# A change to a kernel

A Trainium2 kernel in raw Bass. Each change is traced through the code before it is run; then its result is given, and at the end why.

## The inputs

From the reference program:

~~~python
D_MODEL = 1024
BATCH = 1
SEQ = 512
DEPTH = 2
N_MIXERS = 4
HEAD_DIM = 64
ROPE_THETA = 10000.0
NORM_EPS = 1e-6
PLE_DIM = 256
Q_BLOCK = 128
NEG_INF = -1e30
DIFF_HEADS = D_MODEL // (2 * HEAD_DIM)
DIFF_VDIM = 2 * HEAD_DIM
DIFF_IN = 4 * DIFF_HEADS * HEAD_DIM + DIFF_HEADS * DIFF_VDIM
DIFF_OUT = DIFF_HEADS * DIFF_VDIM
DIFF_LAMBDA_STD = 0.1
NSA_HEADS = D_MODEL // HEAD_DIM
NSA_GROUPS = 4
NSA_CMP_LEN = 32
NSA_CMP_STRIDE = 16
NSA_CMP_HIDDEN = 128
NSA_SLC_BLOCK = 64
NSA_TOPN = 16
NSA_N_LOCAL = 2
NSA_WINDOW = 512
NSA_Q_CHUNK = 16
NSA_FORCE_BONUS = 1e4
NSA_IN = NSA_HEADS * HEAD_DIM + 6 * NSA_GROUPS * HEAD_DIM + 3 * NSA_HEADS
NSA_OUT = NSA_HEADS * HEAD_DIM
MOBA_HEADS = D_MODEL // HEAD_DIM
MOBA_BLOCK = 256
MOBA_TOPK = 3
MOBA_Q_CHUNK = 8
MOBA_IN = 3 * MOBA_HEADS * HEAD_DIM
MOBA_OUT = MOBA_HEADS * HEAD_DIM
DIL_PATTERNS = ((128, 1), (512, 4), (2048, 16))
DIL_HEADS = 8
DIL_Q_BLOCK = 64
DIL_IN = len(DIL_PATTERNS) * 3 * DIL_HEADS * HEAD_DIM
~~~

The reference program's inputs, by name, type and shape:

~~~text
x: float32 [1, 512, 1024]
p: float32 [2, 1, 512, 256]
positions: int32 [1, 512]
norm_gains: float32 [2, 4, 1024]
ple_norm_g: float32 [2, 1024]
ple_gate_w: float32 [2, 1024, 1024]
ple_proj_w: float32 [2, 256, 1024]
ffn_w_up: float32 [2, 1024, 5632]
ffn_conv_w: float32 [2, 3, 5632]
ffn_conv_b: float32 [2, 5632]
ffn_w_down: float32 [2, 2816, 1024]
diff_w_in: float32 [1, 1024, 3072]
diff_w_out: float32 [1, 1024, 1024]
diff_lam_q1: float32 [1, 64]
diff_lam_k1: float32 [1, 64]
diff_lam_q2: float32 [1, 64]
diff_lam_k2: float32 [1, 64]
diff_subln_g: float32 [1, 128]
nsa_w_in: float32 [1, 1024, 2608]
nsa_w_out: float32 [1, 1024, 1024]
nsa_ck_pos: float32 [1, 32, 64]
nsa_ck_w1: float32 [1, 32, 64, 128]
nsa_ck_w2: float32 [1, 128, 64]
nsa_cv_pos: float32 [1, 32, 64]
nsa_cv_w1: float32 [1, 32, 64, 128]
nsa_cv_w2: float32 [1, 128, 64]
moba_w_in: float32 [0, 1024, 3072]
moba_w_out: float32 [0, 1024, 1024]
dil_w_in: float32 [0, 1024, 4608]
dil_w_out: float32 [0, 512, 1024]
~~~

## The kernel

This version passes the check below. Parts that the changes do not touch are left out, as marked.

~~~python
from contextlib import ExitStack, contextmanager
import math
import numpy as np
import concourse.bass as bass
import concourse.mybir as mybir
F32 = mybir.dt.float32
F32R = mybir.dt.float32r
BF16 = mybir.dt.bfloat16
I32 = mybir.dt.int32
ALU = mybir.AluOpType
ACT = mybir.ActivationFunctionType
AX = mybir.AxisListType
P = 128
SEQ = 512
D = 1024
TT = SEQ // P
KT = D // P
HEAD = 64
HALF = D // 2
# ... lines 20 to 32 left out
N_CMP = (SEQ - CMP_LEN) // CMP_STRIDE + 1
# ... lines 34 to 38 left out
RING = 4
RAW = 2
PLAN, _at = {}, 0
for _name, _n in (("v", 8), ("qk", 2 * DIFF_HEADS), ("out0", 8), ("up0", 2 * FT), ("down0", FT),
# ... lines 43 to 45 left out
    PLAN[_name] = _at
# ... lines 47 to 59 left out
        self.engine, self.sem, self.base, self.n = engine, sem, 0, 0
# ... lines 61 to 70 left out
        before = self.base + self.n
# ... lines 72 to 76 left out
def trunk(nc, x_in, w_in, const_in, gain_in, conv_in, subln_in, lam_in, pos_in, pT_in, w1_in,
          cpos_in, w2_in, out):
    ctx = ExitStack()
    with ctx:
# ... lines 81 to 83 left out
        nT_hi = sb("nT_hi", [P, KT, SEQ], F32R)
        nT_lo = sb("nT_lo", [P, KT, SEQ], F32R)
        w_raw = [sb(f"w_raw{i}", [P, D]) for i in range(RAW)]
        w_hi = [sb(f"w_hi{i}", [P, D], F32R) for i in range(RING)]
        w_lo = [sb(f"w_lo{i}", [P, D], F32R) for i in range(RING)]
        cosT = sb("cosT", [P, SEQ])
        sinT = sb("sinT", [P, SEQ])
# ... lines 91 to 107 left out
        y0 = sb("y0", [P, TT, HALF])
# ... lines 109 to 115 left out
        def overlay(*parts):
            with ExitStack() as on:
                return [sb(*part, on=on) for part in parts]
        const, pos_i, ang, turn, xn0, red, lam_v, lam_p = overlay(
            ("const", [P, C_ALL], F32), ("pos_i", [P, SEQ], I32), ("ang", [P, SEQ], F32),
            ("turn", [P, SEQ], F32), ("xn0", [P, TT, D], F32), ("red", [P, SEQ], F32), ("lam_v", [P, 4, HEAD], F32), ("lam_p", [P, 2, HEAD], F32))
        (V, oT0_hi, oT0_lo, qT0, qT1, kT0, kT1, sh, t1, t2, q_sh, q_t1, pr, amix, pT, o_raw, o_nrm, o_sq) = overlay(
            ("V", [P, TT, D], F32), ("oT0_hi", [P, KT, SEQ], F32R), ("oT0_lo", [P, KT, SEQ], F32R),
            ("qT0", [P, SEQ], F32), ("qT1", [P, SEQ], F32), ("kT0", [P, SEQ], F32), ("kT1", [P, SEQ], F32),
            ("sh", [P, SEQ], F32), ("t1", [P, SEQ], F32), ("t2", [P, SEQ], F32),
            ("q_sh", [P, SEQ], F32), ("q_t1", [P, SEQ], F32),
            ("pr", [P, 2, 2, SEQ], F32), ("amix", [P, 2, SEQ], F32), ("pT", [P, 2, SEQ], F32),
            ("o_raw", [P, TT, P], F32), ("o_nrm", [P, TT, P], F32), ("o_sq", [P, TT, P], F32))
        qT, kT = [qT0, qT1], [kT0, kT1]
        hT_hi, hT_lo = overlay(("hT_hi", [P, FT, SEQ], F32R), ("hT_lo", [P, FT, SEQ], F32R))
        pe_raw, pe_hi, pe_lo, sg = overlay(
            ("pe_raw", [P, 2, SEQ], F32), ("pe_hi", [P, 2, SEQ], F32R), ("pe_lo", [P, 2, SEQ], F32R),
            ("sg", [P, TT, HALF], F32))
        keep1 = [("oT1_hi", [P, KT, SEQ], F32R), ("oT1_lo", [P, KT, SEQ], F32R),
                 ("kcmp", [P, GROUPS, N_PAD], F32), ("kc", [P, GROUPS, 2, N_PAD], F32R), ("Vblk", [P, GROUPS, GHEADS * HEAD], F32),
                 ("gates", [P, TT, 3 * D // HEAD], F32)]
        (oT1_hi, oT1_lo, kcmp, kc, Vblk, gates, w1k, w1v, KR, VR, hid_k, hid_v, w2, cbias, gT, ksh, kt1, kt2) = overlay(
            *keep1, ("w1k", [P, CMP_LEN // 2, CMP_HIDDEN], F32), ("w1v", [P, CMP_LEN // 2, CMP_HIDDEN], F32),
            ("KR", [P, GROUPS + 1, SEQ], F32), ("VR", [P, GROUPS + 1, SEQ], F32),
            ("hid_k", [P, GROUPS, N_PAD], F32), ("hid_v", [P, GROUPS, N_PAD], F32),
            ("w2", [P, 2, HEAD], F32), ("cbias", [P, 2], F32), ("gT", [P, SEQ], F32),
            ("ksh", [HEAD, SEQ], F32), ("kt1", [HEAD, SEQ], F32), ("kt2", [HEAD, SEQ], F32))
        (_, _, _, _, _, _, cm, Vg, vT, Kh, Kl, Q0, Q1, Q2, Q3, gp, gpT, sc, pc, pcT, oc,
         og) = overlay(
            *[("again_" + n, s, d) for n, s, d in keep1],
            ("cm", [P, 2, TT * N_PAD], F32),
            ("Vg", [P, TT, P + HEAD], F32), ("vT", [P, SEQ], F32),
            ("Kh", [P, 2, SEQ], F32R), ("Kl", [P, 2, SEQ], F32R),
            ("Q0", [P, SEQ], F32R), ("Q1", [P, SEQ], F32R), ("Q2", [P, SEQ], F32R), ("Q3", [P, SEQ], F32R),
            ("gp", [P, 2, 2, SEQ], F32), ("gpT", [P, 2, 2, SEQ], F32),
            ("sc", [P, TT, GHEADS, N_PAD], F32), ("pc", [P, TT, GHEADS, N_PAD], F32),
            ("pcT", [P, TT, P], F32), ("oc", [P, TT, GHEADS, HEAD], F32),
            ("og", [P, TT, P], F32))
        Q = [Q0, Q1, Q2, Q3]
        gsh, gt1 = xn[:, 0:SEQ], xn[:, SEQ:2 * SEQ]
        rot = [y0[:, 2, :], y0[:, 3, :], vT[:, :]]
        opair = y0
        banks_a = ctx.enter_context(nc.psum_tensor("banks_a", [P, 4, 512], F32))
        banks_b = ctx.enter_context(nc.psum_tensor("banks_b", [P, 4, 512], F32))
        A, B = [banks_a[:, n, :] for n in range(4)], [banks_b[:, n, :] for n in range(4)]
        names = """
        x_in0 x_in1 x_in2 x_in3 consts_in gain_in gpost_in conv_in lamv_in pos_in sub_in
        w_in0 w_in1 w_hi_done w_lo_done units_done tile_done
        consts_ready rope_in rope_tab lam_sum lam_exp lam_ready
        std_done xn_done xT_done nhi_done nlo_done x_updated
        y0_done ystd_done v_done
        qhalf_done qrope_done krope_done scores_done negmax_done probs_done mix_done mixT_done ovar_done orinv_done pT_done pv_done
        oraw_done onrm_done oT_done oThi_done oTlo_done
        aff_done gateconv_done conv_done gelu_done h_done hhi_done hlo_done
        ple_in pehi_done pelo_done sig_done xhalf_done
        cmpw_in kr_done shifted_done gsig_done gatesT_done hid_done gelc_done kv_done kvc_done kchi_done kclo_done pad_ready cm_in
        groupkv_done ghi_done glo_done gkx_done vT_done vTt_done vg_done
        csc_done cexp_in cexp_done cp_done cpT_done cpTc_done coc_done oc_done
        gscores_done gnegmax_done gprobs_done gT_done gpTa_done gpTv_done gpv_done
        oread_done opair_done goT_done goThi_done goTlo_done
        out_done chain_act chain_dve chain_pool
        """.split()
        S = {n: ctx.enter_context(nc.semaphore(n)) for n in names}
        block = ctx.enter_context(nc.Block())
        def tok(t):
            return slice(t * P, (t + 1) * P)
# ... lines 182 to 188 stand in the diff
        def _(sp):
            for t in range(TT):
                sp.dma_start(x[:, t, :], x_in[:, t, :]).then_inc(S[f"x_in{t}"], 16)
                if t < RAW:
                    sp.dma_start(w_raw[t][:, :], w_in[t, :, :]).then_inc(S[f"w_in{t}"], 16)
            with sp.Fori(1, UNITS // RAW) as i:
                for r in range(RAW):
                    sp.wait_ge(S["w_lo_done"], i * RAW + (r + 1 - RAW))
                    sp.dma_start(w_raw[r][:, :], w_in[bass.ds(i * RAW + r, 1), :, :].rearrange("a p n -> (a p) n"))\
                        .then_inc(S[f"w_in{r}"], 16)
            for u in range(UNITS // RAW * RAW, UNITS):
                sp.wait_ge(S["w_lo_done"], u + 1 - RAW)
                sp.dma_start(w_raw[u % RAW][:, :], w_in[u, :, :]).then_inc(S[f"w_in{u % RAW}"], 16)
            for t in range(TT):
                sp.wait_ge(S["x_updated"], 4 * (3 * LAYERS - 1) + t + 1)
                sp.dma_start(out[:, t, :], x[:, t, :]).then_inc(S["out_done"], 16)
            sp.wait_ge(S["out_done"], 16 * TT)
        @block.gpsimd
        def _(pool):
            chain = Chain(pool, S["chain_pool"])
            link = chain.link
            for n, c in enumerate((-0.5, 1.5)):
                link(pool.memset(coef[:, n, :], c))
            def low(k, slot, u1):
                pool.wait_ge(S["w_hi_done"], u1)
                pool.tensor_tensor(w_lo[slot][:, :], w_raw[k % RAW][:, :], w_hi[slot][:, :].bitcast(F32),
                                   ALU.subtract).then_inc(S["w_lo_done"], 1)
            def lows(start, end):
                whole = (end - start) // RING
                with pool.Fori(0, whole) as i:
                    for k in range(RING):
                        low(start + k, (start + k) % RING, start + i * RING + (k + 1))
                for u in range(start + whole * RING, end):
                    low(u, u % RING, u + 1)
            def o_normed(h):
                pool.wait_ge(S["ovar_done"], h + 1)
                v, e, y = osum[:, 0, :], osum[:, 1, :], osum[:, 2, :]
                link(pool.tensor_tensor(v, v, coef[:, 0, :], ALU.mult))
                for n in range(NEWTON):
# ... lines 228 to 242 left out
            ahead = PLAN["qk"] + RING + 4
            lows(0, ahead)
            with chain.loop(0, (DIFF_HEADS - 2) // 2, 2 * (4 * NEWTON + 1)) as i:
                for p in range(2):
                    o_normed(2 * i + p)
                    query_rope(2 * i + (p + 2), p)
                    for k in range(2):
                        u = ahead + 2 * p + k
                        low(u, u % RING, u + 4 * i + 1)
# ... lines 252 to 255 left out
        def _(act):
# ... lines 257 to 261 left out
            def w_high(u, i=0, per=0):
                if u >= UNITS:
                    return
                if u >= RING:
                    act.wait_ge(S["units_done"], u + 1 - RING + per * i)
                act.wait_ge(S[f"w_in{u % RAW}"], 16 * (u // RAW + 1) + 16 * (per // RAW) * i)
                act.activation(w_hi[u % RING][:, :], w_raw[u % RAW][:, :], ACT.Copy).then_inc(S["w_hi_done"], 1)
# ... lines 269 to 276 left out
            def nT_high(q, t):
                for b, bank in enumerate(xT_banks(q, t)):
                    act.wait_ge(S["xT_done"], 8 * q + 2 * t + b + 1)
                    signal(act.activation(nT_hi[:, 4 * b:4 * b + 4, tok(t)],
                                          bank.rearrange("p (k n) -> p k n", k=4), ACT.Copy),
                           "nhi_done", 8 * q + 2 * t + b + 1)
            def gains(q, r):
                if q:
                    act.wait_ge(S["nlo_done"], 8 * q)
                act.dma_start(g_pre[:, :], gain_in[GAINS * (q // 3) + 2 * (q % 3), :, :]).then_inc(S["gain_in"], 16)
                if r is not None:
                    act.dma_start(g_post[:, :], gain_in[GAINS * (r // 2) + 1 + 2 * (r % 2), :, :])\
                        .then_inc(S["gpost_in"], 16)
            def output_norm(r, phase, name, n, q, asked=0):
                U = PLAN[name]
                for k in range(asked, n // 2):
                    w_high(U + k + RING)
                for t in range(TT):
                    act.wait_ge(S["y0_done"], 4 * r + t + 1)
                    link(act.activation(junk[:, 0:HALF], y0[:, t, :], ACT.Square, accum_out=yss[:, 0, t:t + 1]))
                    link(act.activation(yst[:, 0, t:t + 1], yss[:, 0, t:t + 1], ACT.Identity, bias=eps[:, :],
                                        scale=1.0 / D))
                for k in range(n // 2, n - 4):
                    w_high(U + k + RING)
                def y_std(t):
                    if t < TT - 1:
                        act.wait_ge(S["tile_done"], 3 * phase + t + 1)
                    else:
                        act.wait_ge(S["units_done"], U + n)
                    link(act.activation(junk[:, 0:HALF], A[t][:, :], ACT.Square, accum_out=yss[:, 1, t:t + 1]))
# ... lines 307 to 320 left out
            def mlp(layer, name):
                U = PLAN[name]
                def pair(i, p, peeled):
# ... lines 324 to 326 left out
                    def affine(v, dst, bank):
                        act.wait_ge(S["units_done"], U + 2 * j + v + 1)
                        f = j + v * FT
                        signal(act.activation(dst, bank[:, :], ACT.Identity, bias=conv[:, bass.ds(4 * f + 3, 1)],
# ... lines 331 to 333 left out
                    w_high(U + RING + 2 * p, i, RING)
# ... lines 335 to 338 left out
                    w_high(U + RING + 2 * p + 1, i, RING)
# ... lines 340 to 347 left out
            def embed(layer, q, phase):
                Ua, Up, Ub = (PLAN[f"gate{layer}a"], PLAN[f"ple{layer}"], PLAN[f"gate{layer}b"])
                act.wait_ge(S["units_done"], Ua)
                act.dma_start(pe_raw[:, :, :], pT_in[layer, :, :, :]).then_inc(S["ple_in"], 16)
                act.wait_ge(S["ple_in"], 16 * (layer + 1))
                signal(act.activation(pe_hi[:, :, :], pe_raw[:, :, :], ACT.Copy), "pehi_done", layer + 1)
                for k in range(4):
                    w_high(Ua + k + RING)
                def sigmoid(half, t, bank):
                    signal(act.activation(sg[:, t, :], bank[t][:, :], ACT.Sigmoid), "sig_done",
                           8 * layer + 4 * half + t + 1)
                for t in range(TT):
                    sigmoid(0, t, A)
                for k in range(2):
                    w_high(Up + k + RING)
                def second(t):
                    if t < TT - 1:
                        act.wait_ge(S["tile_done"], 3 * phase + t + 1)
                    else:
                        act.wait_ge(S["units_done"], Ub + 4)
                    act.wait_ge(S["xhalf_done"], 4 * layer + t + 1)
                    sigmoid(1, t, B)
# ... lines 370 to 404 left out
            UV = PLAN["v"] + RING
# ... lines 406 to 417 left out
            def exps(h, p, qt):
                for c in range(2):
# ... lines 420 to 423 left out
                    signal(act.activation(pr[:, qt % 2, c, 0:n], B[2 * (qt % 2) + c][:, 0:n], ACT.Exp,
# ... lines 425 to 444 left out
            def head(h, p, first=False, last=False, i=0, per=0, u=0):
                exps(h, p, 0)
                exps(h, p, 1)
                if not first:
# ... lines 449 to 456 left out
                if not first:
# ... lines 458 to 461 left out
            UH = PLAN["qk"] + RING
# ... lines 463 to 465 left out
            head(0, 0, first=True, u=UH + 2)
# ... lines 467 to 471 left out
            w_high(PLAN["out0"] + RING)
# ... lines 473 to 485 left out
            for g in range(GROUPS):
                w_high(PLAN["cmp"] + RING + g)
                act.activation(VR[0:HEAD, g, :], A[g][HEAD:P, :], ACT.Copy).then_inc(S["shifted_done"], 1)
                act.activation(VR[HEAD:P, g, 0:SEQ - 1], A[g][HEAD:P, 1:SEQ], ACT.Copy).then_inc(S["shifted_done"], 1)
                act.wait_ge(S["kr_done"], g + 1)
                act.activation(KR[HEAD:P, g, 0:SEQ - 1], KR[0:HEAD, g, 1:SEQ], ACT.Copy)\
                    .then_inc(S["shifted_done"], 1)
            w_high(PLAN["cmp"] + RING + GROUPS)
            act.wait_ge(S["units_done"], PLAN["branch"] + 1)
            signal(act.activation(gT[:, :], B[2], ACT.Sigmoid), "gsig_done", 1)
# ... lines 496 to 519 left out
            def group(g, first, i=0, u=0, per=0):
                def step(h, k):
                    return 16 * g + 4 * h + k
                def gexps(h, k):
                    qt = ORDER[k]
                    n = (qt + 1) * P
                    for c in range(2):
                        act.wait_ge(S["gnegmax_done"], step(h, k) + 1)
                        if not (first and h == 0 and k < 2):
                            act.wait_ge(S["gT_done"], 2 * step(h, k) - 2)
                        signal(act.activation(gp[:, k % 2, c, 0:n], B[2 * (k % 2) + c][:, 0:n], ACT.Exp,
# ... lines 531 to 533 left out
                def gp_turned(h, k):
                    n = (ORDER[k] + 1) * P
                    act.wait_ge(S["gT_done"], 2 * step(h, k) + 1)
                    if not (first and h == 0 and k < 2):
# ... lines 538 to 546 left out
                if not first:
# ... lines 548 to 566 left out
                act.wait_ge(S["units_done"], PLAN["group"] + 4 * g + 4)
                signal(act.activation(vT[:, :], B[3], ACT.Copy), "vT_done", g + 1)
# ... lines 569 to 583 left out
            UG = PLAN["group"] + RING
# ... lines 585 to 587 left out
            w_high(PLAN["out1"] + RING)
# ... lines 589 to 596 left out
        def _(dve):
# ... lines 598 to 602 left out
            def prepare(q, t):
                if t == 0:
                    dve.wait_ge(S["gain_in"], 16 * (q + 1))
                elif q:
# ... lines 607 to 611 left out
            def nT_low(q, t):
                for b, bank in enumerate(xT_banks(q, t)):
                    dve.wait_ge(S["nhi_done"], 8 * q + 2 * t + b + 1)
                    signal(dve.tensor_tensor(nT_lo[:, 4 * b:4 * b + 4, tok(t)],
                                             bank.rearrange("p (k n) -> p k n", k=4),
                                             nT_hi[:, 4 * b:4 * b + 4, tok(t)].bitcast(F32), ALU.subtract),
                           "nlo_done", 8 * q + 2 * t + b + 1)
            def output_norm(r, phase, name, n, q):
                U = PLAN[name]
                dve.wait_ge(S["units_done"], U + n // 2)
                for t in range(TT):
                    signal(dve.tensor_copy(y0[:, t, :], B[t][:, :]), "y0_done", 4 * r + t + 1)
                dve.wait_ge(S["gpost_in"], 16 * (r + 1))
                def update(t):
                    dve.wait_ge(S["ystd_done"], 4 * r + t + 1)
                    link(dve.reciprocal(yst[:, 2, t:t + 1], yst[:, 1, t:t + 1]))
                    halves = (y0[:, t, :], slice(0, HALF)), (A[t], slice(HALF, D))
                    for y, cols in halves:
                        chain.step(dve.scalar_tensor_tensor(y, y, yst[:, 2, t:t + 1], g_post[:, cols], ALU.mult,
                                                            ALU.mult))
                    chain.wait(1)
                    chain.step(dve.tensor_tensor(x[:, t, 0:HALF], x[:, t, 0:HALF], y0[:, t, :], ALU.add))
                    chain.wait(1)
                    dve.tensor_tensor(x[:, t, HALF:D], x[:, t, HALF:D], A[t], ALU.add).then_inc(S["x_updated"], 1)
# ... lines 636 to 644 left out
            def rope(bank, dst, name, value, rows=slice(0, P), tmp=None, scale=1.0):
                s_, a_, b_ = tmp
                chain.step(dve.tensor_tensor(a_, bank[rows, :], cosT[rows, :], ALU.mult))
                link(dve.stream_shuffle(s_, bank[rows, :], [(n + 16) % 32 for n in range(32)]))
                link(dve.scalar_tensor_tensor(b_, s_, scale, sinT[rows, :], ALU.mult, ALU.mult))
                signal(dve.scalar_tensor_tensor(dst, a_, scale, b_, ALU.mult, ALU.add), name, value)
            def mlp(layer, name):
                def pair(i, p):
                    j = 2 * i + p
                    def taps(v, dst, bank):
                        f = j + v * FT
                        dve.wait_ge(S["aff_done"], 2 * FT * layer + 2 * j + v + 1)
                        link(dve.scalar_tensor_tensor(dst[:, 1:SEQ], bank[:, 0:SEQ - 1], conv[:, bass.ds(4 * f + 1, 1)],
                                                      dst[:, 1:SEQ], ALU.mult, ALU.add))
                        last = dve.scalar_tensor_tensor(dst[:, 2:SEQ], bank[:, 0:SEQ - 2], conv[:, bass.ds(4 * f, 1)],
                                                        dst[:, 2:SEQ], ALU.mult, ALU.add)
# ... lines 661 to 674 left out
            def embed(layer, q, phase):
                Up = PLAN[f"ple{layer}"]
                dve.wait_ge(S["pehi_done"], layer + 1)
                signal(dve.tensor_tensor(pe_lo[:, :, :], pe_raw[:, :, :], pe_hi[:, :, :].bitcast(F32), ALU.subtract),
                       "pelo_done", layer + 1)
                dve.wait_ge(S["units_done"], Up + 1)
                for t in range(TT):
                    dve.wait_ge(S["sig_done"], 8 * layer + t + 1)
                    link(dve.tensor_tensor(sg[:, t, :], sg[:, t, :], B[t][:, :], ALU.mult))
                    signal(dve.tensor_tensor(x[:, t, 0:HALF], x[:, t, 0:HALF], sg[:, t, :], ALU.add), "xhalf_done",
                           4 * layer + t + 1)
                dve.wait_ge(S["units_done"], Up + 2)
                def second(t):
                    dve.wait_ge(S["sig_done"], 8 * layer + 4 + t + 1)
                    link(dve.tensor_tensor(sg[:, t, :], sg[:, t, :], A[t][:, :], ALU.mult))
                    signal(dve.tensor_tensor(x[:, t, HALF:D], x[:, t, HALF:D], sg[:, t, :], ALU.add), "x_updated",
# ... lines 691 to 736 left out
            for half in range(2):
                dve.wait_ge(S["units_done"], PLAN["v"] + 4 * (half + 1))
                for t in range(TT):
                    signal(dve.tensor_copy(V[:, t, half * HALF:(half + 1) * HALF], (A, B)[half][t][:, :]), "v_done",
                           4 * half + t + 1)
# ... lines 742 to 774 left out
            def query_half(h):
                dve.wait_ge(S["units_done"], PLAN["qk"] + 2 * h + 1)
# ... lines 777 to 779 left out
            def head_rope(h, p, k):
                dve.wait_ge(S["units_done"], PLAN["qk"] + 2 * h + k + 1)
                rope(A[k], (qT, kT)[k][p][:, :], ("qrope_done", "krope_done")[k], h + 1,
                     tmp=(sh[:, :], t1[:, :], t2[:, :]), scale=(1.0, SCALE)[k])
            def head(h, p, first=False, last=False):
# ... lines 785 to 789 left out
                if not first:
# ... lines 791 to 793 left out
                if first:
                    head_rope(h + 1, 1 - p, 0)
                elif not last:
                    query_half(h + 1)
                mix(h, p, 3)
                if not first:
# ... lines 800 to 804 left out
            head(0, 0, first=True)
# ... lines 806 to 815 left out
            for g in range(GROUPS):
                dve.wait_ge(S["units_done"], PLAN["cmp"] + g + 1)
                rope(A[g], KR[0:HEAD, g, :], "kr_done", g + 1, rows=slice(0, HEAD),
                     tmp=(ksh[:, :], kt1[:, :], kt2[:, :]))
                if g == 0:
                    for pad in (hid_k[:, :, N_CMP:N_PAD], hid_v[:, :, N_CMP:N_PAD], KR[:, GROUPS, CMP_LEN:SEQ],
                                VR[:, GROUPS, CMP_LEN:SEQ]):
# ... lines 823 to 831 left out
            def group(g, first):
                def step(h, k):
                    return 16 * g + 4 * h + k
                U = PLAN["group"]
# ... lines 836 to 863 left out
                for n in range(3):
                    dve.wait_ge(S["units_done"], U + 4 * g + (n + 1))
                    rope(B[n], rot[n], "groupkv_done", 3 * g + n + 1, tmp=tmp, scale=(SCALE, SCALE, 1.0)[n])
                    if n == 0 and not first:
# ... lines 868 to 875 left out
                    if n == 1 and first:
# ... lines 877 to 882 left out
                for m in range(2):
                    ts_ = slice(2 * m, 2 * m + 2)
# ... lines 885 to 902 left out
                link(dve.reciprocal(cst[:, 2, :], cst[:, 1, :]))
                for t in range(TT):
                    ts_ = slice(t * GHEADS, (t + 1) * GHEADS)
                    chain.step(dve.tensor_tensor(
                        cst[:, 2, ts_], cst[:, 2, ts_],
                        gates[:, t, bass.ds(12 * g, 12)].rearrange("p (h b) -> p h b", b=3)[:, :, 0], ALU.mult))
                chain.wait(0)
                gmaxima(*seq[1])
                def blocks_out(m):
                    dve.wait_ge(S["coc_done"], 2 * g + m + 1)
                    src = A[1 - m].rearrange("p (th n) -> p th n", n=HEAD)
                    dst = oc[:, 2 * m:2 * m + 2, :, :].rearrange("p t h n -> p (t h) n")
                    signal(dve.tensor_tensor(
                        dst, src, cst[:, 2, 8 * m:8 * m + 8].unsqueeze(2).broadcast_to([P, 8, HEAD]), ALU.mult),
                        "oc_done", 2 * g + m + 1)
                blocks_out(0)
                for n, (h, k) in enumerate(seq):
                    gp_turned(h, k)
                    if n + 2 < len(seq):
                        gmaxima(*seq[n + 2])
                    if n == 0:
                        blocks_out(1)
                    if k == TT - 1:
                        weights_of_branches(h)
                    if h and k == 0:
                        read_branches(h - 1)
                    if h and k == 1:
                        add_branches(h - 1)
                read_branches(GHEADS - 1)
                add_branches(GHEADS - 1)
            group(0, True)
            with chain.loop(1, GROUPS, 3 * 3 + 4 + 1 + 1 + 2 + TT + 4 * 4) as g:
                group(g, False)
            for m in range(2):
                goT_low(2 * GROUPS - 2 + m, m)
            output_norm(2, 3, "out1", 8, 4)
            mlp(1, "up1")
            output_norm(3, 4, "down1", FT, 5)
            embed(1, None, 5)
# ... lines 942 to 947 stand in the diff
            def transposes(q, t):
# ... lines 949 to 974 stand in the diff
                    weights(U + n + 1)
# ... lines 976 to 986 stand in the diff
                    if free:
                        free(t)
                    for n in units:
                        if t == 0:
                            weights(U + n + 1)
                        if n == units[2]:
                            within(t)
                        m = of_tiles(U, n, (t,), banks, lhs_hi, lhs_lo, n_k)
                        if t == TT - 1:
                            m.then_inc(S["units_done"], 1)
# ... lines 997 to 1020 stand in the diff
                def within(t):
                    if t >= 2:
                        if t == 2:
                            pe.wait_ge(S["y0_done"], 4 * r + 4)
                        transposes(q, t - 2)
                by_tile(U, range(n - 4, n), A, lhs_hi, lhs_lo, n_k, within)
            def mlp(layer, name, q):
                U = PLAN[name]
                feature_start(U, q)
                with pe.Fori(1, FT // 2) as i:
                    for p in range(2):
# ... lines 1032 to 1045 stand in the diff
                    weights(Up + half + 1)
# ... lines 1047 to 1054 stand in the diff
                def within(t):
                    if q is not None and t >= 2:
                        if t == 2:
                            pe.wait_ge(S["sig_done"], 8 * layer + 6)
                        transposes(q, t - 2)
                by_tile(Ub - 4, range(4, 8), B, nT_hi, nT_lo, KT, within, free)
            pe.wait_ge(S["consts_ready"], 4)
            for t in range(TT + 1):
# ... lines 1063 to 1073 stand in the diff
            by_unit(PLAN["v"], range(4, 8), B, nT_hi, nT_lo, KT)
# ... lines 1075 to 1084 stand in the diff
                n = (qt + 1) * P
                if not (isinstance(h, int) and h == 0 and qt < 2):
                    pe.wait_ge(S["probs_done"], 8 * h + 2 * qt - 2)
                for c in range(2):
                    rows = slice(HEAD * c, HEAD * c + HEAD)
                    pe.matmul(B[2 * (qt % 2) + c][:, 0:n], qT[p][rows, tok(qt)], kT[p][rows, 0:n], start=True,
                              stop=False)
                for c in range(2):
                    pe.matmul(B[2 * (qt % 2) + c][:, n - P:n], ident_b[:, :], causal_b[:, :], start=False,
                              stop=True).then_inc(S["scores_done"], 1)
            def turn_mix(h, qt):
                pe.wait_ge(S["mix_done"], 4 * h + qt + 1)
                if not (isinstance(h, int) and h == 0 and qt == 0):
                    pe.wait_ge(S["pT_done"], 4 * h + qt)
                for kb in range(qt + 1):
                    m = transpose(A[2][:, kb * P:(kb + 1) * P], amix[:, qt % 2, kb * P:(kb + 1) * P])
                m.then_inc(S["mixT_done"], 1)
            def values(h, qt):
                pe.wait_ge(S["pT_done"], 4 * h + qt + 1)
                if qt == 0 and not (isinstance(h, int) and h == 0):
                    pe.wait_ge(S["oraw_done"], h)
                for kb in range(qt + 1):
                    m = pe.matmul(A[3][:, tok(qt)], pT[:, qt % 2, kb * P:(kb + 1) * P],
                                  V[:, kb, bass.ds(h * P, P)], start=kb == 0, stop=kb == qt)
                m.then_inc(S["pv_done"], 1)
            def turn_o(h):
                pe.wait_ge(S["onrm_done"], h + 1)
                for t in range(TT):
                    m = transpose(A[2][:, tok(t)], o_nrm[:, t, :])
                m.then_inc(S["oT_done"], 1)
            def head(h, p, first=False, last=False):
                def proj(*parts):
                    if not last:
                        for part in parts:
                            project(h + 1, part, 1 - p)
                pe.wait_ge(S["qrope_done"], h + 1)
                pe.wait_ge(S["krope_done"], h + 1)
                scores(h, p, 0)
                scores(h, p, 1)
                proj(0, 1)
                turn_mix(h, 0)
                scores(h, p, 2)
                values(h, 0)
                turn_mix(h, 1)
                scores(h, p, 3)
                proj(2)
                values(h, 1)
                turn_mix(h, 2)
                proj(3)
                if not first:
                    pe.wait_ge(S["pT_done"], 4 * h + 3)
                    turn_o(h - 1)
                proj(4, 5)
                if not first:
                    pe.wait_ge(S["oTlo_done"], h)
                turn_mix(h, 3)
                values(h, 2)
                values(h, 3)
            pe.wait_ge(S["v_done"], 4)
            for part in range(6):
                project(0, part, 0)
            pe.wait_ge(S["v_done"], 8)
            head(0, 0, first=True)
            with pe.Fori(0, (DIFF_HEADS - 2) // 2) as i:
                for p in range(2):
                    head(2 * i + (p + 1), (p + 1) % 2)
            head(DIFF_HEADS - 1, 1, last=True)
            def last_head(n):
                if n == 2:
                    turn_o(DIFF_HEADS - 1)
                if n == 3:
                    pe.wait_ge(S["oTlo_done"], DIFF_HEADS)
            output(PLAN["out0"], 8, 1, oT0_hi, oT0_lo, KT, 0, last_head)
            mlp(0, "up0", 1)
            down(0, "down0", 2, 1)
            embed(0, 3, 2)
# ... lines 1161 to 1167 stand in the diff
            pe.wait_ge(S["pad_ready"], 1)
            for kv, (w1, Z) in enumerate(((w1k, KR), (w1v, VR))):
                tokens_ = Z[:, :, :].rearrange("p g (n l) -> p g n l", l=CMP_STRIDE)
                for m in range(CMP_LEN // 2):
                    l = 2 * m
                    ins = pe.matmul(A[kv][:, 0:(GROUPS + 1) * N_CMP], w1[:, m, :],
                                    tokens_[:, :, l // CMP_STRIDE:l // CMP_STRIDE + N_CMP, l % CMP_STRIDE],
                                    start=m == 0, stop=m == CMP_LEN // 2 - 1)
                ins.then_inc(S["hid_done"], 1)
            pe.wait_ge(S["gsig_done"], 1)
            for t in range(TT):
                m = transpose(A[3][:, tok(t)], gT[:, tok(t)])
            m.then_inc(S["gatesT_done"], 1)
            def compressed_kv():
                pe.wait_ge(S["gelc_done"], 2)
                pe.matmul(A[2][0:HEAD, 0:P], w2[:, 0, :], hid_k[:, :, :].rearrange("p g n -> p (g n)"), start=True,
                          stop=True).then_inc(S["kv_done"], 1)
                for g in range(GROUPS):
                    m = pe.matmul(A[2][0:N_PAD, P + HEAD * g:P + HEAD * g + HEAD], hid_v[:, g, :], w2[:, 1, :],
                                  start=True, stop=True)
                m.then_inc(S["kv_done"], 1)
            def gturn_o(m):
                for t in range(TT):
                    mm = transpose(A[2 + m][:, tok(t)], opair[:, m, tok(t)])
                mm.then_inc(S["goT_done"], 1)
            def group(g, first):
                def step(h, k):
                    return 16 * g + 4 * h + k
                def compressed_scores():
                    pe.wait_ge(S["glo_done"], 6 * g + 4)
                    if first:
                        pe.wait_ge(S["kvc_done"], GHEADS)
                        pe.wait_ge(S["kclo_done"], 1)
                    else:
                        pe.wait_ge(S["oread_done"], 8 * g)
                    for t in range(TT):
                        for h in range(GHEADS):
                            n = (t % 2) * GHEADS + h
                            m = pe.matmul(A[t // 2][:, n * 2 * N_PAD:(n + 1) * 2 * N_PAD], Q[h][:, tok(t)],
                                          kc[:, bass.ds(g, 1), :, :].rearrange("p a b n -> p (a b n)"), start=True,
                                          stop=True)
                    m.then_inc(S["csc_done"], 1)
                def cturn():
                    pe.wait_ge(S["cp_done"], g + 1)
                    if not first:
                        pe.wait_ge(S["goTlo_done"], 2 * g)
                    for t in range(TT):
                        m = transpose(A[3][:, tok(t)], pc[:, t, :, :].rearrange("p h n -> p (h n)"))
                    m.then_inc(S["cpT_done"], 1)
                def vturn():
                    pe.wait_ge(S["vT_done"], g + 1)
                    for t in range(TT):
                        m = transpose(A[0][:, tok(t)], vT[:, tok(t)])
# ... lines 1221 to 1229 left out
                    mm.then_inc(S["coc_done"], 1)
                def gscores(h, k):
                    qt = ORDER[k]
                    n = (qt + 1) * P
                    if (h, k) == (0, 0):
                        pe.wait_ge(S["ghi_done"], 8 * g + 8)
                        pe.wait_ge(S["gkx_done"], 2 * g + 2)
                    elif (h, k) != (0, 1):
                        pe.wait_ge(S["gprobs_done"], 2 * step(h, k) - 2)
                    for c in range(2):
                        for rows, K in ((slice(0, P), Kh), (side(h % 2), Kl)):
                            pe.matmul(B[2 * (k % 2) + c][:, 0:n], Q[h][rows, tok(qt)], K[rows, c, 0:n],
                                      start=K is Kh, stop=False)
                    for c in range(2):
                        pe.matmul(B[2 * (k % 2) + c][:, n - P:n], ident_b[:, :], causal_b[:, :], start=False,
                                  stop=True).then_inc(S["gscores_done"], 1)
                def gturn(h, k):
                    pe.wait_ge(S["gprobs_done"], 2 * step(h, k) + 2)
                    if not (first and h == 0 and k == 0):
                        pe.wait_ge(S["gpTa_done"], step(h, k))
                        pe.wait_ge(S["gpTv_done"], step(h, k))
                    for c in range(2):
                        for kb in range(ORDER[k] + 1):
                            m = transpose(A[2 + c][:, kb * P:(kb + 1) * P], gp[:, k % 2, c, kb * P:(kb + 1) * P])
                        m.then_inc(S["gT_done"], 1)
                def gvalues(h, k):
                    qt = ORDER[k]
                    pe.wait_ge(S["gpTa_done"], step(h, k) + 1)
                    pe.wait_ge(S["gpTv_done"], step(h, k) + 1)
                    if (h, k) == (0, 0):
                        pe.wait_ge(S["oc_done"], 2 * g + 2)
                    elif k == 0:
                        pe.wait_ge(S["oread_done"], 8 * g + 2 * h)
                    for c in range(2):
                        for kb in range(qt + 1):
                            m = pe.matmul(A[c][:, tok(qt)], gpT[:, k % 2, c, kb * P:(kb + 1) * P],
                                          Vg[:, kb, HEAD * c:HEAD * c + P], start=kb == 0, stop=kb == qt)
                    m.then_inc(S["gpv_done"], 1)
                U = PLAN["group"]
# ... lines 1269 to 1275 stand in the diff
                        pe.wait_ge(S["opair_done"], 4 * g)
                        for m in range(2):
                            gturn_o(m)
                    if n == 2:
                        compressed_scores()
                cturn()
                gscores(*seq[0])
                vturn()
                gscores(*seq[1])
                cvalues(0)
                for n, (h, k) in enumerate(seq):
                    gturn(h, k)
                    if n + 2 < len(seq):
                        gscores(*seq[n + 2])
                    if n:
                        gvalues(*seq[n - 1])
                    else:
                        cvalues(1)
                gvalues(*seq[-1])
            group(0, True)
            with pe.Fori(1, GROUPS) as g:
                group(g, False)
            def last_pairs(n):
                if n == 1:
                    pe.wait_ge(S["opair_done"], 4 * GROUPS)
                    for m in range(2):
                        gturn_o(m)
                if n == 3:
                    pe.wait_ge(S["goTlo_done"], 2 * GROUPS)
            output(PLAN["out1"], 8, 4, oT1_hi, oT1_lo, KT, 2, last_pairs)
            mlp(1, "up1", 4)
            down(1, "down1", 5, 3)
            embed(1, None, 5)
def by_features(w):
    k, n = w.shape
    return w.reshape(k // P, P, n // P, P).transpose(2, 1, 0, 3).reshape(n // P, P, D)
def by_tokens(w):
    k = w.shape[0]
    return w.reshape(k // (2 * P), 2, P, 2, HALF).transpose(3, 0, 2, 1, 4).reshape(-1, P, D)
# ... lines 1315 to 1317 left out
def pack(i):
# ... lines 1319 to 1326 left out
    part = {n: nw[:, at[j]:at[j + 1]] for j, n in enumerate(("kc", "vc", "ks", "vs", "kw", "vw"))}
    for n in ("kc", "ks", "kw"):
        part[n] = rotary(part[n])
    pair = lambda a, b, g: np.concatenate([part[a][:, g * HEAD:(g + 1) * HEAD], part[b][:, g * HEAD:(g + 1) * HEAD]], 1)
# ... lines 1331 to 1359 left out
def kernel(**inputs):
# ... lines 1361 to 1366 left out
    arrays = {
# ... lines 1368 to 1374 left out
        "pos": np.broadcast_to(i["positions"].reshape(1, SEQ), (P, SEQ)),
        "pT": i["p"][:, 0].reshape(LAYERS, SEQ, 2, P).transpose(0, 3, 2, 1),
# ... lines 1377 to 1391 left out
    return got.transpose(1, 0, 2).reshape(1, SEQ, D)
~~~

## The check

Each version is built for the chip and then run in the instruction-level simulator with its race detector on. The run must end, and the outputs must be finite and agree with the reference within bounds. A version can fail by a data race, a semaphore race, a deadlock, NaN or inf, wrong values, a read of memory that it has not written, or a refusal by the build. The simulator fills memory that was never written with NaN and refuses most reads of bytes that still belong to an earlier tile.

## Change 1, to the kernel above

~~~diff
--- before.py
+++ after.py
@@ -182,7 +182,7 @@
         def side(m):
             return slice(m * HEAD, (m + 1) * HEAD)
         def xT_banks(q, t):
-            return ((A[0], A[1]), (A[2], A[3]), (B[0], B[1]), (B[2], B[3]))[t] if q == 0 else (B[0], B[1])
+            return (B[2], B[3]) if q == 0 and t % 2 else (B[0], B[1])
         def normed(q, t):
             return xn0[:, t, :] if q == 0 else xn[:, :]
         @block.sync
@@ -942,6 +942,8 @@
         @block.tensor
         def _(pe):
             def weights(u):
+                pe.wait_ge(S["w_hi_done"], u)
+            def weights_low(u):
                 pe.wait_ge(S["w_lo_done"], u)
             def transpose(dst, src):
                 return pe.matmul(dst, src, ident[:, :], start=True, stop=True, is_transpose=True)
@@ -949,26 +951,23 @@
                 pe.wait_ge(S["xn_done"], 4 * q + t + 1)
                 if q and t:
                     pe.wait_ge(S["nlo_done"], 8 * q + 2 * t)
+                elif t >= 2:
+                    pe.wait_ge(S["nlo_done"], 2 * (t - 1))
                 for b, bank in enumerate(xT_banks(q, t)):
                     for k in range(4):
                         m = transpose(bank[:, k * P:(k + 1) * P], normed(q, t)[:, (4 * b + k) * P:(4 * b + k + 1) * P])
                     m.then_inc(S["xT_done"], 1)
-            def features(bank, slot, rhs_hi, rhs_lo, part=None, cols=slice(0, SEQ)):
-                steps = [(k, pas) for k in range(KT) for pas in range(3)]
-                if part is not None:
-                    steps = steps[8 * part:8 * part + 8]
-                for k, pas in steps:
+            def features(u, bank, slot, rhs_hi, rhs_lo, part=None, cols=slice(0, SEQ), low_ready=None):
+                for pas in range(3) if part is None else (part,):
+                    if pas == 1 and low_ready is not None:
+                        pe.wait_ge(S["nlo_done"], low_ready)
+                    if pas == 2:
+                        weights_low(u + 1)
                     w = (w_hi, w_hi, w_lo)[pas][slot]
                     r = (rhs_hi, rhs_lo, rhs_hi)[pas]
-                    m = pe.matmul(bank[:, cols], w[:, k * P:(k + 1) * P], r[:, k, cols], start=(k, pas) == (0, 0),
-                                  stop=(k, pas) == (KT - 1, 2))
-                return m
-            def tokens(bank, slot, c, lhs_hi, lhs_lo, kk, t, n_k):
-                for pas in range(3):
-                    w = (w_hi, w_lo, w_hi)[pas][slot]
-                    a = (lhs_hi, lhs_hi, lhs_lo)[pas]
-                    m = pe.matmul(bank[:, :], a[:, kk, tok(t)], w[:, c * HALF:(c + 1) * HALF],
-                                  start=(kk, pas) == (0, 0), stop=(kk, pas) == (n_k - 1, 2))
+                    for k in range(KT):
+                        m = pe.matmul(bank[:, cols], w[:, k * P:(k + 1) * P], r[:, k, cols], start=(k, pas) == (0, 0),
+                                      stop=(k, pas) == (KT - 1, 2))
                 return m
             def by_unit(U, units, banks, lhs_hi, lhs_lo, n_k, before=None):
                 for n in units:
@@ -976,11 +975,19 @@
                     if before:
                         before(n)
                     of_tiles(U, n, range(TT), banks, lhs_hi, lhs_lo, n_k).then_inc(S["units_done"], 1)
-            def of_tiles(U, n, tiles, banks, lhs_hi, lhs_lo, n_k):
-                for c in range(2):
-                    kk = 2 * n + c - (n_k if 2 * n >= n_k else 0)
-                    for t in tiles:
-                        m = tokens(banks[t], (U + n) % RING, c, lhs_hi, lhs_lo, kk, t, n_k)
+            def of_tiles(U, n, tiles, banks, lhs_hi, lhs_lo, n_k, low_ready=None):
+                first = 2 * n - (n_k if 2 * n >= n_k else 0)
+                for pas in range(3):
+                    if pas == 1 and low_ready is not None:
+                        pe.wait_ge(S["nlo_done"], low_ready)
+                    if pas == 2:
+                        weights_low(U + n + 1)
+                    w = (w_hi, w_hi, w_lo)[pas][(U + n) % RING]
+                    a = (lhs_hi, lhs_lo, lhs_hi)[pas]
+                    for c in range(2):
+                        for t in tiles:
+                            m = pe.matmul(banks[t][:, :], a[:, first + c, tok(t)], w[:, c * HALF:(c + 1) * HALF],
+                                          start=(first + c, pas) == (0, 0), stop=(first + c, pas) == (n_k - 1, 2))
                 return m
             def by_tile(U, units, banks, lhs_hi, lhs_lo, n_k, within, free=None):
                 for t in range(TT):
@@ -997,24 +1004,25 @@
                     if t < TT - 1:
                         m.then_inc(S["tile_done"], 1)
             def cross(U, q, part):
-                pe.wait_ge(S["nlo_done"], 8 * q + 4)
+                pe.wait_ge(S["nhi_done"], 8 * q + 4)
                 weights(U + 1)
-                part(0, 0)
+                part(0, 0, 8 * q + 4)
                 transposes(q, 2)
                 weights(U + 2)
-                part(1, 0)
+                part(1, 0, None)
                 transposes(q, 3)
                 weights(U + 3)
-                part(2, 0)
-                pe.wait_ge(S["nlo_done"], 8 * q + 8)
+                part(2, 0, None)
+                pe.wait_ge(S["nhi_done"], 8 * q + 8)
                 for n in range(3):
-                    part(n, 1).then_inc(S["units_done"], 1)
+                    part(n, 1, 8 * q + 8).then_inc(S["units_done"], 1)
             def feature_part(U):
-                return lambda n, m: features(A[n], (U + n) % RING, nT_hi, nT_lo, cols=slice(256 * m, 256 * m + 256))
+                return lambda n, m, ready: features(U + n, A[n], (U + n) % RING, nT_hi, nT_lo,
+                                                    cols=slice(256 * m, 256 * m + 256), low_ready=ready)
             def feature_start(U, q):
                 cross(U, q, feature_part(U))
                 weights(U + 4)
-                features(A[3], (U + 3) % RING, nT_hi, nT_lo).then_inc(S["units_done"], 1)
+                features(U + 3, A[3], (U + 3) % RING, nT_hi, nT_lo).then_inc(S["units_done"], 1)
             def output(U, n, q, lhs_hi, lhs_lo, n_k, r, before=None):
                 by_unit(U, range(n // 2), B, lhs_hi, lhs_lo, n_k, before)
                 by_unit(U, range(n // 2, n - 4), A, lhs_hi, lhs_lo, n_k)
@@ -1032,14 +1040,15 @@
                         pe.wait_ge(S["conv_done"], FT * layer + 2 * i + (p - 1))
                         for v in range(2):
                             weights(U + (2 * p + v + 1) + 4 * i)
-                            features(A[2 * p + v], (U + 2 * p + v) % RING, nT_hi, nT_lo).then_inc(S["units_done"], 1)
+                            features(U + (2 * p + v) + 4 * i, A[2 * p + v], (U + 2 * p + v) % RING, nT_hi, nT_lo)\
+                                .then_inc(S["units_done"], 1)
             def down(layer, name, q, r):
                 def hidden(n):
                     pe.wait_ge(S["hlo_done"], FT * layer + min(2 * n + 2, FT))
                 output(PLAN[name], FT, q, hT_hi, hT_lo, FT, r, hidden)
             def embed(layer, q, after_q):
                 Ua, Up, Ub = PLAN[f"gate{layer}a"], PLAN[f"ple{layer}"], PLAN[f"gate{layer}b"]
-                cross(Ua, after_q, lambda n, m: of_tiles(Ua, n, (2 * m, 2 * m + 1), A, nT_hi, nT_lo, KT))
+                cross(Ua, after_q, lambda n, m, ready: of_tiles(Ua, n, (2 * m, 2 * m + 1), A, nT_hi, nT_lo, KT, ready))
                 by_unit(Ua, (3,), A, nT_hi, nT_lo, KT)
                 pe.wait_ge(S["pelo_done"], layer + 1)
                 for half, banks in enumerate((B, A)):
@@ -1047,8 +1056,7 @@
                     for t in range(TT):
                         if half:
                             pe.wait_ge(S["sig_done"], 8 * layer + t + 1)
-                        for c in range(2):
-                            m = tokens(banks[t], (Up + half) % RING, c, pe_hi, pe_lo, c, t, 2)
+                        m = of_tiles(Up + half, 0, (t,), banks, pe_hi, pe_lo, 2)
                     m.then_inc(S["units_done"], 1)
                 def free(t):
                     pe.wait_ge(S["xhalf_done"], 4 * layer + t + 1)
@@ -1063,11 +1071,11 @@
                 if t < TT:
                     transposes(0, t)
                 if t:
-                    pe.wait_ge(S["nlo_done"], 2 * t)
-                    if t == 1:
-                        weights(PLAN["v"] + 2)
+                    pe.wait_ge(S["nhi_done"], 2 * t)
                     for n in range(2):
-                        m = of_tiles(PLAN["v"], n, (t - 1,), A, nT_hi, nT_lo, KT)
+                        if t == 1:
+                            weights(PLAN["v"] + n + 1)
+                        m = of_tiles(PLAN["v"], n, (t - 1,), A, nT_hi, nT_lo, KT, 2 * t)
                         if t == TT:
                             m.then_inc(S["units_done"], 1)
             by_unit(PLAN["v"], range(2, 4), A, nT_hi, nT_lo, KT)
@@ -1075,10 +1083,10 @@
             def project(h, part, p):
                 k = part // 3
                 if part % 3 == 0:
-                    pe.wait_ge(S["w_lo_done"], PLAN["qk"] + 2 * h + k + 1)
+                    weights(PLAN["qk"] + 2 * h + k + 1)
                     if not (isinstance(h, int) and h == 0):
                         pe.wait_ge(S[("qrope_done", "krope_done")[k]], h)
-                m = features(A[k], (PLAN["qk"] + 2 * p + k) % RING, nT_hi, nT_lo, part % 3)
+                m = features(PLAN["qk"] + 2 * h + k, A[k], (PLAN["qk"] + 2 * p + k) % RING, nT_hi, nT_lo, part % 3)
                 if part % 3 == 2:
                     m.then_inc(S["units_done"], 1)
             def scores(h, p, qt):
@@ -1161,7 +1169,7 @@
             feature_start(PLAN["cmp"], 3)
             U = PLAN["branch"]
             weights(U + 1)
-            features(B[2], U % RING, nT_hi, nT_lo).then_inc(S["units_done"], 1)
+            features(U, B[2], U % RING, nT_hi, nT_lo).then_inc(S["units_done"], 1)
             pe.wait_ge(S["kr_done"], GROUPS)
             pe.wait_ge(S["shifted_done"], 3 * GROUPS)
             pe.wait_ge(S["cmpw_in"], 80)
@@ -1269,7 +1277,7 @@
                 seq = [(h, k) for h in range(GHEADS) for k in range(TT)]
                 for n in range(4):
                     weights(4 * g + (U + n + 1))
-                    features(B[n], (U + n) % RING, nT_hi, nT_lo).then_inc(S["units_done"], 1)
+                    features(4 * g + (U + n), B[n], (U + n) % RING, nT_hi, nT_lo).then_inc(S["units_done"], 1)
                     if n == 0 and first:
                         compressed_kv()
                     if n == 0 and not first:
~~~

### Trace

1. The hunks, in order.
- `xT_banks`: for q == 0, even tiles use B[0],B[1] and odd tiles B[2],B[3]; A is no longer used.
- `weights` waits on `w_hi_done`; the new `weights_low` waits on `w_lo_done`.
- `transposes`: for q == 0 and t >= 2 it adds a wait on `nlo_done`.
- `features`: gains `u` and `low_ready`, and the pass is now the outer loop. `tokens` is removed.
- `of_tiles`: the same three passes, with its own waits.
- `cross`: waits on `nhi_done` first and hands `nlo_done` targets to its parts.
- `mlp`, `embed`, the v loop, `project`, the branch unit and `group`: calls adapted.

2. Transposes of q = 0. t=0 writes B[0],B[1] and t=1 writes B[2],B[3], both for the first time. May t=2 overwrite B[0] while it is still read? It waits `2 * (t - 1)` = 2. `nT_low(0,0)` signals values 1 and 2, each after `dve.wait_ge(S["nhi_done"], ...)`, so both readers are finished. t=3 waits 4, which is tile 1's second value. ACT and DVE call the same `xT_banks`, so all three engines agree. While PE writes B[2], the other two read B[0] or B[1], which are different banks.

3. The v loop. At t=1 PE runs `transposes(0, 1)`, waits `nhi_done` >= 2, then runs tile 0 into A[0]. `nT_hi` tile 0 is complete at values 1 and 2. Pass 1 waits `nlo_done` >= 2 before reading `nT_lo`, and pass 2 waits `w_lo_done` >= n+1. `weights(PLAN["v"] + n + 1)` runs for n=0 and n=1 at t=1. At t=4 `low_ready` is 8, so every B reader is done before `by_unit(PLAN["v"], range(4, 8), B, ...)` writes B. Both units increment `units_done` at t=4, as the old loop did.

Could the new wait in `transposes` block for ever? At t=2 PE has already met nlo 2 in the t=1 trip, and at t=3 it has met 4, so neither adds a dependency.

4. Accumulation in `of_tiles`. For n=0, first=0: pass 0, c=0 carries `start` once per tile bank, and no other matmul has (first+c, pas) == (0,0) in that half. For n=3, n_k=8, first=6: c=1, pass 2 gives (7,2) and `stop`. For n=4, first=0 again, in the other half's banks. For down, n_k = FT and the same formula subtracts n_k. For the ple unit, n=0 and n_k=2: k = 0,1, start at (0,0), stop at (1,2), slot `(Up+half) % RING`, low wait Up+half+1. The tiles interleave only across banks. The Trainium skill's PSUM page says a first matmul clears bits over the whole bank, so only one start per open group matters; that holds.

5. `features`. Pairings are w_hi·r_hi, w_hi·r_lo, w_lo·r_hi: the same three products as before. Part 0 starts at (0,0), and part 2 stops at (7,2). With `part` set, eight k steps are run per part, 24 in all, equal to the old three slices of eight. In `cross` the 0:256 group of A[0] closes before the 256:512 group opens, so the second start clears only finished bits and keeps the data.

6. Weight indices.
- `project`: unit qk+2h+k, slot from 2p+k. In the loop h+1 = 2i+p+2 with side 1-(p+1)%2 = p, so the parity matches, and the low wait is that unit plus 1. `project(0, ...)` gives qk+0 and qk+1.
- `mlp`: u = U+2p+v+4i, one less than the count in `weights`.
- `group`: 4g+U+n.
- `by_tile(Ub - 4, range(4, 8))`: u runs from Ub to Ub+3, low counts Ub+1 to Ub+4.

7. Ring reuse. Could ACT overwrite `w_hi` while Pool still reads it for `low`? `w_high(u)` waits `units_done` >= u+1-RING. That increment sits on a matmul after pass 2, whose wait is `w_lo_done` >= unit+1. This holds for `features`, for `by_unit`, for `by_tile` at t=3 and for `part(n, 1)`. `w_lo` reuse follows through `w_hi_done`, which ACT raises only after that wait. PE's earlier reads of `w_hi` precede the increment, since matmuls complete in program order, as the skill's TensorE page states.

8. `cross`, first writes to A before nlo. A[0] is written once nhi reaches 8q+4. Could DVE's `update` still read A? That nhi value needs tile 1's transposes, which wait `xn_done` 4q+2; x tiles 0 and 1 have then been updated, so A[0] and A[1] have been read. For features, `part(1, ...)` follows `transposes(q, 2)` (xn 4q+3) and writes A[1]; `part(2, ...)` follows xn 4q+4 and writes A[2]. In embed, m=0 touches A[0],A[1] only; m=1 comes after nhi 8q+8. The normalisation body is partly left out.

9. `nT_lo` inside `cross`. `part(0, 0, 8q+4)` waits before pass 1; parts 1 and 2 with None follow on the same queue and read columns 0:256 only. The next reads are under 8q+8. `transposes(q, 2)` still waits nlo 8q+4 before reusing B[0],B[1], and `transposes(q, 3)` waits 8q+6. Later B users (`output`'s first half, the ple unit) come after the 8q+8 wait inside `part(0, 1, ...)`. ACT's next overwrite of `nT_hi` needs a later `xT_done`, issued after that wait, so DVE's reads of `nT_hi` are covered as well.

10. Semaphores and progress. `nhi_done` and `w_hi_done` are raised by ACT alone in the printed lines, and were already waited on by DVE and Pool. Each PE wait for lo has moved later or is met already, and an nhi or w_hi wait is implied by the old one; no new cycle is formed. In the attention loop Pool's `low` sits behind `o_normed` and `query_rope`; PE now reaches the lo wait at part 2 rather than part 0, so it blocks on fewer earlier results.

Did the old wait for w_lo protect other PSUM? A[0] and A[1] in `project` have explicit `qrope_done`/`krope_done` waits for every head but the first, which follows the `v_done` wait; from the second group on, `group`'s B[n] follows the last `gturn`, which waits `gprobs_done`; branch B[2] follows the nlo 8q+8 wait.

11. Names. `tokens` had two callers, `of_tiles` and `embed`, both rewritten; all printed `features` calls carry `u`. Operand dtypes and shapes are unchanged, and no buffer grows.

12. The riskiest new access is the early pass-0 write into A[0] in `cross` before nlo; the nhi 8q+4 wait, through xT and `xn_done`, closes it. Next is t=2 on B[0], closed by `2 * (t - 1)`. No fault is found, so the forecast is that the version passes.

Verdict before the run: it passes the check (chance of passing: 92 in 100).

### Result

The version passed the check. It also gave the right result on a Trainium2 chip.

## Why change 1 passed

A near version failed with a data race:

~~~text
PsumBankConflict: PSUM bank conflict (core 0): PE WRITE(banks_a) and the earlier DVE READ(banks_a) both use PSUM bank 0, partitions 0-31, and nothing orders them: the earlier instruction is DVE instruction #9 and engine PE is only synchronized with DVE instructions through #8.
Prior Instruction I-2710 : DVE TensorTensor wait:S[nhi_done]>=1 out=[dt.float32r@nT_lo_set:[[4096, 128], [512, 4], [1, 128]]] in=[dt.float32@banks_a_set:[[2048, 128], [1, 512]], dt.float32@nT_hi_set:[[4096, 128], [512, 4], [1, 128]]] op=AluOpType.subtract  update:S[nlo_done]++1
[cut]
~~~

From that version to this one:

~~~diff
--- before.py
+++ after.py
@@ -183,5 +183,5 @@
             return slice(m * HEAD, (m + 1) * HEAD)
         def xT_banks(q, t):
-            return ((A[0], A[1]), (A[2], A[3]), (B[0], B[1]), (B[2], B[3]))[t] if q == 0 else (B[0], B[1])
+            return (B[2], B[3]) if q == 0 and t % 2 else (B[0], B[1])
         def normed(q, t):
             return xn0[:, t, :] if q == 0 else xn[:, :]
@@ -952,4 +952,6 @@
                 if q and t:
                     pe.wait_ge(S["nlo_done"], 8 * q + 2 * t)
+                elif t >= 2:
+                    pe.wait_ge(S["nlo_done"], 2 * (t - 1))
                 for b, bank in enumerate(xT_banks(q, t)):
                     for k in range(4):
~~~

The place most easily broken is the first `v` loop. At t=1, of `nhi_done` and `nlo_done`, PE now waits only `pe.wait_ge(S["nhi_done"], 2 * t)` before `of_tiles` starts its hi·hi pass into A; `nlo_done` is awaited there only before pass 1. At t=1 the first matmul writes A[0], while DVE may still be reading tile 0's transposes for `nT_low`.

The near version kept tile 0's transposes in A[0], A[1]. Its message shows that DVE read: wait `nhi_done` >= 1, `banks_a` in, `nlo_done` out, unordered against a PE write to bank 0. The PE instruction is not named; it is likely the first pass of tile 0 of `v`.

This version returns `(B[2], B[3]) if q == 0 and t % 2 else (B[0], B[1])`, so no q = 0 transpose sits in A. Reusing B for t=2 and t=3 creates a new overwrite, which needs `nlo_done` at 2 and 4, the last counts of tiles 0 and 1. The added wait `2 * (t - 1)` states these counts, but pass 1 of `of_tiles` in the trip before has already waited for them on the same queue, so the wait adds no order, as step 3 of the trace says; the new banks alone remove the race. The new banks without that wait were not run.

In the kernel before the change, `pe.wait_ge(S["nlo_done"], 2 * t)` stood ahead of every matmul of the tile and protected A. The rule, from the message and the PSUM skill page, is that two engines may not use one bank and quadrant unordered.

The trace in hindsight. The forecast was right. Step 2 was decisive for B: it shows that ACT and DVE follow the new banks, and that counts 2 and 4 guard their reuse. The A side got less than it needed: step 1 notes that A is no longer used, but step 3 lets tile 0 start in A[0] after `nhi_done` >= 2 without asking whether DVE could still read A. Step 12 then names `cross` and B[0] as the riskiest accesses, not that write, where the near version raced. Step 8 leaned on a left-out normalisation body, as it says; the pass supports that reading.

To carry over. When a wait on the last reader of a PSUM bank is moved later so that part of an accumulation can start early, check which bank that reader uses against the bank the early matmuls write. If the reader is moved to other banks, check also the wait before each reuse of those.
